# A change to a kernel

A Trainium2 kernel in raw Bass. Each change is traced through the code before it is run; then its result is given, and at the end why.

## The inputs

From the reference program:

~~~python
D_MODEL = 1024
BATCH = 1
SEQ = 512
DEPTH = 1
HEAD_DIM = 64
RWKV_WIDTH = D_MODEL // 2
RWKV_HEADS = RWKV_WIDTH // HEAD_DIM
DECAY_LORA = 64
ICLR_LORA = 64
RWKV_GN_EPS = 64e-5
NSA_WIDTH = D_MODEL // 4
NSA_HEADS = NSA_WIDTH // HEAD_DIM
N_BRANCH = 3
CMP_BLOCK = 32
CMP_STRIDE = 16
SEL_BLOCK = 64
SEL_TOPK = 16
WINDOW = 512
MEM_LEN = 256
MEM_WIDTH = D_MODEL // 4
MEM_HEADS = 4
MEM_HEAD_DIM = MEM_WIDTH // MEM_HEADS
MIX_WIDTH = RWKV_WIDTH + NSA_WIDTH + MEM_WIDTH
ROPE_THETA = 500000.0
ROPE_DIM = HEAD_DIM // 4
Q_BLOCK = 128
NORM_EPS = 1e-6
NEG_INF = -1e30
FORCE_SCORE = 1e4
RWKV_SIZES = (RWKV_WIDTH, RWKV_WIDTH, RWKV_WIDTH, RWKV_WIDTH, DECAY_LORA, ICLR_LORA)
NSA_SIZES = (NSA_WIDTH, NSA_WIDTH, NSA_HEADS * N_BRANCH) + (HEAD_DIM,) * 6
MEM_SIZES = (MEM_WIDTH, MEM_WIDTH)
RWKV_COLS = sum(RWKV_SIZES)
NSA_COLS = sum(NSA_SIZES)
MEM_COLS = sum(MEM_SIZES)
IN_COLS = RWKV_COLS + NSA_COLS + MEM_COLS
DEPTH_2 = 2
CHUNK = 64
QBLOCK = 128
EPS = 1e-6
SB_DH = 64
def setup_inputs(seed=0):
    out = dict(first_inputs(seed))
    for name, value in second_inputs(seed + 1).items():
        if name != "x":
            out[name + "_2"] = value
    return out
def setup_inputs(seed=0):
    import zlib
    import numpy as np
    out = dict(_drawn_inputs(seed))
    spreads = {}
    factors = {'rwkv_w_up': 8.0,
     'rwkv_k_k': 3.803,
     'rwkv_ln_w': 3.191,
     'rwkv_ln_b': 6.769,
     'nsa_gate_b': 4.463,
     'nsa_out_g': 2.962,
     'mem_out_g': 2.835,
     'ev_norm_2': 3.02,
     'diff_lq1_2': 8.0,
     'diff_subln_2': 5.265,
     'mla_g_cq_2': 8.0,
     'mla_g_ckv_2': 8.0,
     'od_norm_2': 6.231,
     'xa_norm_2': 8.0,
     'xa_mem_norm_2': 8.0,
     'final_norm_2': 2.845}
    for name, (base, spread) in spreads.items():
        noise = np.random.default_rng([zlib.crc32(name.encode()), seed]).standard_normal(out[name].shape)
        drawn = base * np.exp(spread * noise) if base else spread * noise
        out[name] = jnp.asarray(drawn.astype(out[name].dtype))
    for name, factor in factors.items():
        out[name] = (out[name] * factor).astype(out[name].dtype)
    return out
~~~

## The kernel

This version passes the check below. Parts that the changes do not touch are left out, as marked.

~~~python
from contextlib import ExitStack
from itertools import zip_longest
import concourse.bass as bass
from concourse import mybir
F32 = mybir.dt.float32
F32R = mybir.dt.float32r
ALU = mybir.AluOpType
ACT = mybir.ActivationFunctionType
AX = mybir.AxisListType.X
P = 128
T = 512
ND = 8
# ... lines 13 to 24 left out
def offsets(cols):
    at, out = 0, {}
# ... lines 27 to 35 left out
        self.at, self.release = {}, {}
# ... lines 37 to 44 left out
    def tell(self, eng, *key, frees=None):
        self.n[eng] += 1
        self.at[eng, key] = self.n[eng]
        if frees is not None:
            self.release[frees] = (eng, key)
        return self.sems[eng], 1
    def also(self, eng, *key):
        self.at[eng, key] = self.n[eng]
    def done(self, eng, *key):
        return self.sems[eng], 0 if self.counting else self.at[eng, key]
    def own(self, eng):
        return self.sems[eng], self.n[eng]
# ... lines 57 to 62 left out
        self.which, self.turn = which, 0
    def take(self, *key, bank=None):
        if bank is None:
            bank = self.which[self.turn % len(self.which)]
            self.turn += 1
        self.prev[key], self.holder[bank], self.where[key] = self.holder.get(bank), key, bank
        return self.banks[bank]
    def clear(self, *key):
        prev = self.prev[key]
        if prev is None or self.counting:
            return self.sems["pe"], 0
        return self.done(self.release[prev][0], *self.release[prev][1])
    def bank(self, *key):
        return self.banks[self.where[key]]
# ... lines 77 to 89 left out
    def take(self, *args, **kwargs):
        return self
# ... lines 92 to 102 left out
def r3(ap, n):
    return ap.rearrange("p (j q) -> p j q", j=n)
def wide(ap, n):
    return ap.unsqueeze(1).to_broadcast([128, n, ap.shape[1]])
def mm(pe, out, lhsT, rhs, start, stop):
    return pe.matmul(out, lhsT, rhs, start=start, stop=stop, skip_group_check=True)
def tr(pe, M, out, in_):
    n = in_.shape[0]
    return pe.transpose(out, in_, M.C("ident")[0:n, 0:n])
def round_unit(K, M, a, u):
# ... lines 113 to 115 left out
    a.activation(M.wr[u % 3][:, 0:1024], M.raw[u % 4], ACT.Copy).then_inc(*K.tell("act", "hi", u))
# ... lines 117 to 129 left out
def dense(K, M, pe, key, name, unit, hi, lo, nk=8, m=(0, 128), n=T, wk=0, fresh=None, same=None, last=True):
# ... lines 131 to 143 left out
        done = mm(pe, out, w_lo, hi[k], False, k == nk - 1)
# ... lines 145 to 148 left out
def split_hi(K, M, a, name, i, src, hi, gcol, width=T):
    a.activation(hi, src, ACT.Copy, scale=gcol).then_inc(*K.tell("act", *name, "hi", i))
# ... lines 151 to 154 left out
def square(K, a, name, i, src, acc, tmp, scale=1.0):
    if i >= 3:
        a.wait_ge(*K.done("dve", *name, "sum", i - 2))
    a.activation(tmp[i % 2] if i else acc, src, ACT.Square, scale=scale).then_inc(*K.tell("act", *name, "sq", i))
def add_square(K, v, name, i, acc, tmp):
    v.wait_ge(*K.done("act", *name, "sq", i))
    if i:
        v.wait_ge(*K.own("dve"))
        v.tensor_tensor(acc, acc, tmp[i % 2], ALU.add).then_inc(*K.tell("dve", *name, "sum", i))
def stats_tensor(K, M, pe, name, acc, n=T, last=7, ones="ones"):
# ... lines 165 to 170 left out
    mm(pe, b[:, 0:n], M.C(ones), acc, True, True).then_inc(*K.tell("pe", *name, "ss"))
# ... lines 172 to 174 left out
    K.table = "log"
def rsqrt(K, a, name, dst, src, scale, bias, frees):
    log_table(K, a)
    a.activation(dst, src, ACT.Ln, bias=bias, scale=scale).then_inc(*K.tell("act", *name, "ln", frees=frees))
    a.wait_ge(*K.own("act"))
    a.activation(dst, dst, ACT.Exp, scale=-0.5).then_inc(*K.tell("act", *name, "R"))
def stats_scalar(K, M, a, name, R, d, n=T):
    a.wait_ge(*K.done("pe", *name, "ss"))
    rsqrt(K, a, name, R, K.bank(*name, "ss")[:, 0:n], 1.0 / d, M.PV("eps6"), (*name, "ss"))
def tanh(K, a, out, in_, scale=1.0, bias=0.0):
    K.table = "exp"
    return a.activation(out, in_, ACT.Tanh, scale=scale, bias=bias)
def evac(K, M, v, key, dst, R, m=128, scale=None):
# ... lines 188 to 195 left out
def turn_tensor(K, M, pe, key, src, m=128):
# ... lines 197 to 200 left out
        done = tr(pe, M, b[:, j * m:j * m + m], src[0:m, j * 128:j * 128 + 128])
    done.then_inc(*K.tell("pe", *key, "t"))
def turn_scalar(K, a, key, dst, m=128):
    a.wait_ge(*K.done("pe", *key, "t"))
    a.activation(dst, K.bank(*key, "t")[:, 0:4 * m], ACT.Copy).then_inc(
# ... lines 206 to 210 left out
    def __init__(self, key, items, scale, ready, values, pr, pt, st, mask=None, first=True):
        self.key, self.items, self.scale, self.ready, self.values = key, items, scale, ready, values
        self.pr, self.pt, self.st, self.mask, self.first = pr, pt, st, mask, first
# ... lines 214 to 221 left out
def head_tensor(K, M, pe, h):
    end = len(h.items)
    for step in range(end + 2):
# ... lines 225 to 239 left out
        if n >= 0:
# ... lines 241 to 247 left out
            pe.wait_ge(*K.done("act", *h.key, "pt", n))
            cs = slice(item.i * 128, item.i * 128 + 128)
            for j in range(item.nk // 128):
                for hh in h.heads:
                    pt = h.place(h.pt, n, hh)
# ... lines 253 to 301 left out
def head_scalar(K, M, a, h):
    end = len(h.items)
    for step in range(end + 2):
# ... lines 305 to 315 left out
        if 0 <= n < end:
# ... lines 317 to 319 left out
            for g, group in enumerate(h.banks(n)):
                a.wait_ge(*K.done("pe", *h.key, "t", n, g))
                dst = h.pt[n % 2][0][:, 0:len(group) * nk] if len(group) > 1 else h.place(h.pt, n, group[0])
                a.activation(dst, K.bank(*h.key, "t", n, g)[:, 0:len(group) * nk], ACT.Copy).then_inc(
                    *K.tell("act", *h.key, "pt", n, frees=(*h.key, "t", n, g)))
        yield
def silu_scalar(K, a, key, src, tmp):
    a.wait_ge(*K.done("dve", *key))
    tanh(K, a, tmp, src, scale=0.5).then_inc(*K.tell("act", *key, "th"))
def silu_vector(K, v, key, src, tmp):
    v.wait_ge(*K.done("act", *key, "th"))
    v.tensor_scalar(tmp, tmp, 1.0, 0.5, ALU.add, ALU.mult).then_inc(*K.tell("dve", *key, "sg"))
    v.wait_ge(*K.own("dve"))
    v.tensor_tensor(src, tmp, src, ALU.mult).then_inc(*K.tell("dve", *key, "silu"))
def block_norm_tensor(K, M, pe, key, sq):
# ... lines 335 to 337 left out
    mm(pe, b, M.C("blk"), sq, True, True).then_inc(*K.tell("pe", *key, "bn"))
def block_norm_square(K, a, key, y, sq):
    a.activation(sq, y, ACT.Square).then_inc(*K.tell("act", *key, "bsq"))
# ... lines 341 to 343 left out
def block_norm_vector(K, v, key, y, gcol, sq, gate):
# ... lines 345 to 348 left out
    v.tensor_tensor(y, y, gate, ALU.mult).then_inc(*K.tell("dve", *key, "Y"))
def memory_split_scalar(K, M, a, name, mem, gname, hi, acc, tmp, which=range(ND)):
# ... lines 351 to 354 left out
def memory_split_vector(K, M, v, name, mem, gname, hi, lo, acc, tmp, which=range(ND)):
# ... lines 356 to 358 left out
def memory_tensor(K, M, pe, name, wname, n, hi, lo, acc, tmp):
    first = True
    for a in range(0, n, 2):
        for u in (a, a + 1):
# ... lines 363 to 365 left out
            first = False
            yield
        for u in (a, a + 1):
# ... lines 369 to 371 left out
            pe.wait_ge(*K.clear(*name, "vt", u))
# ... lines 373 to 375 left out
            done.then_inc(*K.tell("pe", *name, "vt", u))
def memory_vector(K, M, v, name, n, kap, R, tmp):
    for a in range(0, n, 2):
# ... lines 379 to 384 left out
        for u in (a, a + 1):
            weight_lo(K, M, v)
            if u >= 2:
                v.wait_ge(*K.done("pe", *name, "vt", u - 2))
            evac(K, M, v, (*name, "v", u), tmp[u % 2][:, 0:256], R)
            yield
def memory_scalar(K, M, a, name, n, vap, R):
    first = True
    for a0 in range(0, n, 2):
        for u in (a0, a0 + 1):
# ... lines 395 to 397 left out
            first = False
            yield
        for u in (a0, a0 + 1):
# ... lines 401 to 403 left out
            a.wait_ge(*K.done("pe", *name, "vt", u))
            a.activation(vap(0, u), b[:, 0:128], ACT.Copy).then_inc(*K.tell("act", *name, "vt0", u))
            a.activation(vap(1, u), b[:, 128:256], ACT.Copy).then_inc(
                *K.tell("act", *name, "vt", u, frees=(*name, "vt", u)))
N0, M0 = ("n", 0), ("m", 0)
def start_tensor(K, M, pe):
# ... lines 410 to 412 left out
    mm(pe, b[:, 0:2], M.C("ones")[0:64, :], M.ls[0:64, 0:2], True, True).then_inc(*K.tell("pe", "lam"))
def start_vector(K, M, v):
# ... lines 415 to 424 left out
    v.tensor_scalar(M.omm, M.PV("mu", 0, 17), -1.0, 1.0, ALU.mult, ALU.add).then_inc(*K.tell("dve", "omm"))
# ... lines 426 to 456 left out
def shifted_vector(K, M, v, key, mu, raw_t, dst):
    evac(K, M, v, key, raw_t, M.first.R)
# ... lines 459 to 461 left out
    v.scalar_tensor_tensor(out=dst[:, 1:T], in0=raw_t[:, 0:T - 1], scalar=M.PV("mu", mu), in1=dst[:, 1:T],
                           op0=ALU.mult, op1=ALU.add).then_inc(*K.tell("dve", *key, "mix"))
def lora_tensor(K, M, pe):
    g = M.first
    dense(K, M, pe, ("wd",), "w_in", 29, M.hi[0], M.lo[0], fresh=N0)
    stats_tensor(K, M, pe, N0, g.x_acc)
def lora_vector(K, M, v):
    g = M.first
# ... lines 470 to 476 left out
def lora_scalar(K, M, a):
    g = M.first
# ... lines 479 to 484 left out
def half(x):
    return slice(x * 64, x * 64 + 64)
def masks_vector(K, M, v):
    v.wait_ge(*K.landed("rm", 3))
    for tile in M.lm2:
        masks = r3(tile, 4)
        v.tensor_copy(masks[64:128, :, 0:64], masks[64:128, :, 64:128]).then_inc(*K.tell("dve", "masks"))
# ... lines 492 to 497 stand in the diff
        for h in range(2):
            K.take(*k, "s4", c, h)
            pe.wait_ge(*K.clear(*k, "s4", c, h))
        if c == 0:
            pe.wait_ge(*K.done("dve", *k, "bh"))
        for z, src in enumerate((L.k, L.a)):
            for h in range(2):
                done = mm(pe, K.bank(*k, "s4", c, h)[:, z * 256:z * 256 + 256],
                          src[half(h), c * 128:c * 128 + 128], L.KR(c)[half(h), :], z == 0, True)
# ... lines 507 to 509 left out
    for h in range(2):
        K.take(*k, "ti", h)
        pe.wait_ge(*K.clear(*k, "ti", h))
    for c, h, q in QUARTERS:
        at = c * 128 + q * 64
# ... lines 515 to 520 stand in the diff
        pe.wait_ge(*K.clear(*k, "X", l))
        pe.wait_ge(*K.done("dve", *k, "T", l - 1))
        for c in range(4):
            done = tr(pe, M, b[:, c * 128:c * 128 + 128], L.T[:, c * 128:c * 128 + 128])
        done.then_inc(*K.tell("pe", *k, "X", l))
# ... lines 526 to 528 left out
        for c, h, q in QUARTERS:
            done = mm(pe, K.bank(*k, "z", l, q)[half(h), c * 64:c * 64 + 64],
                      L.S4[c][h][half(q), 256 + q * 64:320 + q * 64],
                      L.T[half(q), c * 128 + h * 64:c * 128 + h * 64 + 64], c == 0, True)
# ... lines 533 to 537 left out
        pe.wait_ge(*K.done("act", *k, "X", l))
        pe.wait_ge(*K.done("dve", *k, "z", l))
        for c, h, q in QUARTERS:
            if l < 5 or q == 0:
                done = mm(pe, K.bank(*k, "t", l, h)[half(q), c * 64:c * 64 + 64],
# ... lines 543 to 548 stand in the diff
        K.take(*k, "th", h)
        pe.wait_ge(*K.clear(*k, "th", h))
    for c, h, q in QUARTERS:
        at = c * 128 + q * 64
        done = mm(pe, K.bank(*k, "th", h)[half(h), at:at + 64], L.Xt[half(h), at:at + 64],
                  L.Z[half(h), q * 256 + c * 64:q * 256 + c * 64 + 64], c == 0 and q == 0, True)
# ... lines 555 to 559 left out
    for c in range(4):
        for h in range(2):
            at = c * 128 + h * 64
            done = mm(pe, b[64:128, at:at + 64], L.S4[c][h][0:64, 320:384], L.T[0:64, at:at + 64],
# ... lines 564 to 568 left out
    for c in range(4):
        done = tr(pe, M, b[:, c * 128:c * 128 + 128], L.TH[:, c * 128:c * 128 + 128])
# ... lines 571 to 576 left out
    for c in range(4):
        for h in range(2):
            at = c * 128 + h * 64
            done = mm(pe, b[0:64, at:at + 64], L.Z[64:128, at:at + 64],
                      L.XF[64:128, 2 * at + 64:2 * at + 128], c == 0 and h == 0, True)
    done.then_inc(*K.tell("pe", *k, "x12"))
    yield
def inverse_vector(K, M, v, k, L):
    sh = M.first
    if L.after is not None:
        v.wait_ge(*K.done("pe", *L.after))
    for c in range(4):
        for h in range(2):
            v.wait_ge(*K.done("pe", *k, "s4", c))
            v.tensor_tensor(L.S4[c][h], K.bank(*k, "s4", c, h), sh.m512, ALU.mult).then_inc(
# ... lines 592 to 597 left out
    F4 = r3(L.XF, 8)
    v.wait_ge(*K.done("pe", *k, "ti"))
    v.wait_ge(*K.own("dve"))
    for h in range(2):
        v.tensor_tensor(T4[:, :, h, :], r3(K.bank(*k, "ti", h)[:, 0:256], 4), wide(sh.lm(7), 4), ALU.mult).then_inc(
            *K.tell("dve", *k, "ti", h, frees=(*k, "ti", h)))
    v.wait_ge(*K.own("dve"))
    v.tensor_tensor(r3(L.T, 8), r3(L.T, 8), wide(sh.eye, 8), ALU.add).then_inc(*K.tell("dve", *k, "T", 0))
    v.memset(F4[64:128, :, 0:64], 0.0).then_inc(*K.tell("dve", *k, "XF0"))
    yield
    for l in range(1, 6):
        v.wait_ge(*K.done("pe", *k, "z", l))
        for q in range(2):
            v.tensor_tensor(r3(L.Z[:, q * 256:q * 256 + 256], 4), r3(K.bank(*k, "z", l, q)[:, 0:256], 4),
                            wide(sh.lm(l), 4), ALU.mult).then_inc(*K.tell("dve", *k, "z", l, frees=(*k, "z", l, q)))
        if l == 5:
            v.wait_ge(*K.own("dve"))
            v.tensor_tensor(r3(L.Z, 8), r3(L.Z, 8), wide(sh.eye, 8), ALU.add).then_inc(*K.tell("dve", *k, "z", l))
        yield
        v.wait_ge(*K.done("pe", *k, "t", l))
        for h in range(2):
            b = r3(K.bank(*k, "t", l, h)[:, 0:256], 4)
            if l < 5:
                v.tensor_tensor(T4[:, :, h, :], T4[:, :, h, :], b, ALU.add).then_inc(
# ... lines 622 to 626 left out
    v.tensor_copy(L.Z[64:128, :], K.bank(*k, "z6")[64:128, :]).then_inc(*K.tell("dve", *k, "z6", frees=(*k, "z6")))
    yield
    v.wait_ge(*K.done("pe", *k, "x12"))
    v.tensor_copy(F4[0:64, :, 64:128], r3(K.bank(*k, "x12")[0:64, :], 8)).then_inc(
        *K.tell("dve", *k, "XF", frees=(*k, "x12")))
    yield
def inverse_scalar(K, M, a, k, L):
# ... lines 634 to 644 stand in the diff
    for h in range(2):
        a.activation(L.TH[half(h), :], K.bank(*k, "th", h)[half(h), :], ACT.Copy).then_inc(
            *K.tell("act", *k, "th", frees=(*k, "th", h)))
    yield
    F4 = r3(L.XF, 8)
    a.wait_ge(*K.done("pe", *k, "xd"))
    a.wait_ge(*K.done("dve", *k, "XF0"))
    for q in range(2):
        a.activation(F4[half(q), :, half(q)], r3(K.bank(*k, "xd")[half(q), :], 8), ACT.Copy).then_inc(
# ... lines 654 to 659 stand in the diff
    yield
    pe.wait_ge(*K.done("act", "wd"))
    pe.wait_ge(*K.landed("lora", 1))
    for z, name in enumerate(("w", "a")):
        rows = slice(z * 64, z * 64 + 64)
        b = K.take(*k, name)
        pe.wait_ge(*K.clear(*k, name))
        mm(pe, b, sh.lora[rows, i * 128:i * 128 + 128], sh.wdad[rows, :], True, True).then_inc(
# ... lines 668 to 672 left out
    mm(pe, b, M.C("blk"), L.tmp, True, True).then_inc(*K.tell("pe", *k, "kn"))
# ... lines 674 to 679 left out
    pe.wait_ge(*K.clear(*k, "bon"))
    pe.wait_ge(*K.done("dve", *k, "rk"))
    mm(pe, b, M.C("blk"), L.tmp, True, True).then_inc(*K.tell("pe", *k, "bon"))
    for name, src, made in (("vt", L.v, "pv"), ("kt", L.k, "kh"), ("bt", L.a, "bh")):
# ... lines 684 to 748 stand in the diff
    if M.before[i] is not None:
        v.wait_ge(*K.done("pe", "rw", M.before[i], "var"))
    shifted_vector(K, M, v, (*k, "pk"), 4 + i, L.rt, L.k)
    v.wait_ge(*K.own("dve"))
# ... lines 753 to 755 left out
    for name, x in (("w", L.sg), ("a", L.a)):
        v.wait_ge(*K.done("act", *k, name))
        v.tensor_scalar(x, x, 1.0, 0.5, ALU.add, ALU.mult).then_inc(*K.tell("dve", *k, "sg" + name))
        if name == "w":
            v.wait_ge(*K.own("dve"))
            for c in range(4):
                cs = slice(c * 128, c * 128 + 128)
                v.tensor_tensor_scan(L.S[:, cs], M.C("ones"), L.sg[:, cs], 0.0, ALU.mult, ALU.add).then_inc(
                    *K.tell("dve", *k, "scan", c))
    s3 = r3(L.S, 4)
# ... lines 766 to 768 left out
    for c in range(4):
        cs = slice(c * 128, c * 128 + 128)
        v.tensor_scalar(L.S[:, cs], L.S[:, cs], st[:, c:c + 1], None, ALU.subtract).then_inc(
            *K.tell("dve", *k, "cen", c))
    v.wait_ge(*K.own("dve"))
    v.tensor_tensor(st[:, 4:7], s3[:, 0:3, 127], st[:, 1:4], ALU.add).then_inc(*K.tell("dve", *k, "gam"))
# ... lines 775 to 787 left out
    v.scalar_tensor_tensor(out=L.k, in0=L.tmp, scalar=1.0, in1=L.k, op0=ALU.add, op1=ALU.mult).then_inc(
# ... lines 789 to 798 left out
    for half, base in enumerate((L.kr0, L.kr1)):
        v4 = base.rearrange("p (c w q) -> p c w q", c=2, w=2)
        sl = slice(half * 256, half * 256 + 256)
        v.tensor_tensor(v4[:, :, 0, :], r3(L.kk[:, sl], 2), r3(L.Sx[:, sl], 2), ALU.mult).then_inc(
            *K.tell("dve", *k, "kx", half))
# ... lines 804 to 845 stand in the diff
    v.wait_ge(*K.own("dve"))
    v.scalar_tensor_tensor(out=y, in0=y, scalar=M.PV("ln_b", i), in1=L.v, op0=ALU.add, op1=ALU.add).then_inc(
        *K.tell("dve", *k, "yb"))
# ... lines 849 to 854 stand in the diff
    yield
    if i == 0:
        a.wait_ge(*K.done("dve", "a0h"))
    a.wait_ge(*K.done("dve", *k, "kk"))
    a.activation(L.tmp, L.kk, ACT.Square).then_inc(*K.tell("act", *k, "kk2"))
# ... lines 860 to 864 left out
    a.wait_ge(*K.done("dve", *k, "gam"))
    a.activation(st[:, 4:7], st[:, 4:7], ACT.Exp, scale=-DECAY_C).then_inc(*K.tell("act", *k, "gam"))
    a.wait_ge(*K.done("dve", *k, "Sx"))
    a.activation(L.Sx, L.Sx, ACT.Exp, scale=-DECAY_C).then_inc(*K.tell("act", *k, "Ex"))
    a.activation(L.sg, L.S, ACT.Exp, scale=DECAY_C).then_inc(*K.tell("act", *k, "E2"))
    a.wait_ge(*K.own("act"))
    a.activation(L.S, L.S, ACT.Exp, scale=-DECAY_C).then_inc(*K.tell("act", *k, "E"))
# ... lines 872 to 875 left out
    a.activation(L.tmp, L.tmp, ACT.Exp, scale=-0.5).then_inc(*K.tell("act", *k, "kn"))
# ... lines 877 to 880 left out
    yield
    for name, dst, scale in (("vt", L.vt, 1.0), ("kt", L.kt, 1.0), ("bt", L.bt, -1.0)):
        a.wait_ge(*K.done("pe", *k, name))
        a.activation(dst, K.bank(*k, name), ACT.Copy, scale=scale).then_inc(*K.tell("act", *k, name, frees=(*k, name)))
# ... lines 885 to 911 stand in the diff
    pe.wait_ge(*made)
    mm(pe, b, M.C(rot), src, True, True).then_inc(*K.tell("pe", *key, "rot"))
def rope_vector(K, v, key, src, dst, cos, sin, tmp, made=None):
    if made is not None:
# ... lines 916 to 918 left out
    v.tensor_tensor(dst, src, cos, ALU.mult).then_inc(*K.tell("dve", *key, "cos"))
# ... lines 920 to 922 left out
    v.tensor_tensor(dst, dst, tmp, ALU.add).then_inc(*K.tell("dve", *key, "rope"))
def nsa_tensor(K, M, pe):
# ... lines 925 to 932 left out
    for j in range(32):
        for z in range(2):
            pp = slice(z * 64, z * 64 + 64)
# ... lines 936 to 939 left out
    before = None
    for key, u, src in (("q0", 17, s.q[0]), ("q1", 18, s.q[1]), ("ks", 24, s.ks), ("kw", 25, s.kw), ("vsw", 26, s.tmp2)):
# ... lines 942 to 949 left out
        before = (key,), "rot_n", src, K.done("dve", key)
# ... lines 951 to 957 left out
    for z in range(2):
        K.take("cs", z)
        pe.wait_ge(*K.clear("cs", z))
# ... lines 961 to 966 left out
    done.then_inc(*K.tell("pe", "cs"))
# ... lines 968 to 970 left out
def nsa_vector(K, M, v):
# ... lines 972 to 976 left out
    for half in range(2):
        windows = s.kcv[:, half * 16:half * 16 + 496].rearrange("p (b r) -> p r b", b=31)
        pos = M.PV("pos", half * 16, 16).unsqueeze(2).to_broadcast([128, 16, 31])
        v.tensor_tensor(s.kexp[:, half * 496:half * 496 + 496].rearrange("p (r b) -> p r b", r=16), windows, pos,
                        ALU.add).then_inc(*K.tell("dve", "kexp"))
# ... lines 982 to 989 left out
    before = None
    for key, src, dst in (("q0", s.q[0], s.qr[0]), ("q1", s.q[1], s.qr[1]), ("ks", s.ks, s.ks), ("kw", s.kw, s.kw),
                          ("vsw", s.tmp2, None)):
# ... lines 993 to 1001 left out
        before = (key,), src, dst
# ... lines 1003 to 1007 left out
    v.tensor_copy(s.mask[:, 384:T], M.C("causal")).then_inc(*K.tell("dve", "mask"))
# ... lines 1009 to 1012 left out
    for tt in range(4):
        v.tensor_tensor(gl3[:, tt, :], gl3[:, tt, :], M.PV("gate_b", 0, 12), ALU.add).then_inc(
# ... lines 1015 to 1021 left out
    v.wait_ge(*K.done("pe", "cs"))
    for h in range(4):
        v.tensor_tensor(cp3[:, h * 4:h * 4 + 4, :], bv[h % 2][:, h * 4:h * 4 + 4, :], cma, ALU.add).then_inc(
            *K.tell("dve", "cs", h, frees=("cs", h % 2)))
    v.wait_ge(*K.done("act", "gl", "th"))
    v.tensor_scalar(s.gl[:, 0:48], s.gl[:, 0:48], 1.0, 0.5, ALU.add, ALU.mult).then_inc(*K.tell("dve", "gates"))
    v.wait_ge(*K.own("dve"))
    v.tensor_reduce(sc[:, 0:16], cp3, AX, ALU.max).then_inc(*K.tell("dve", "cs", "max"))
# ... lines 1030 to 1034 left out
    v.wait_ge(*K.done("act", "cs", "e"))
# ... lines 1036 to 1039 left out
    v.tensor_reduce(sc[:, 16:32], cp3, AX, ALU.add).then_inc(*K.tell("dve", "cs", "sum"))
    v.wait_ge(*K.own("dve"))
    v.tensor_scalar(sc[:, 16:32], sc[:, 16:32], 1e-30, None, ALU.max).then_inc(*K.tell("dve", "cs", "sum"))
    v.wait_ge(*K.own("dve"))
    v.reciprocal(sc[:, 16:32], sc[:, 16:32]).then_inc(*K.tell("dve", "cs", "rec"))
    gl4 = s.gl[:, 0:48].rearrange("p (t h b) -> p h t b", t=4, h=4)
    v.wait_ge(*K.own("dve"))
    v.tensor_tensor(r3(sc[:, 32:48], 4), r3(sc[:, 16:32], 4), gl4[:, :, :, 0], ALU.mult).then_inc(
# ... lines 1048 to 1052 left out
def nsa_scalar(K, M, a):
# ... lines 1054 to 1071 left out
    a.wait_ge(*K.done("dve", "cs", "sub"))
    a.activation(cp3, cp3, ACT.Exp, scale=0.125).then_inc(*K.tell("act", "cs", "e"))
# ... lines 1074 to 1127 left out
def nsa_heads_scalar(K, M, a, z):
    s = M.nsa
    for hh in range(2):
        h = 2 * z + hh
        a.wait_ge(*K.done("pe", "cpt", h))
        a.activation(s.pt[1][hh][0:31, 0:T], K.bank("cpt", h)[0:31, :], ACT.Copy).then_inc(
# ... lines 1134 to 1201 left out
def split_scalar(K, M, a, name, layer, hi):
    for i in range(ND):
        a.wait_ge(*K.done("dve", "Y", layer, i) if (layer, i) in M.by_dve else K.done("act", "Y", layer, i))
        a.activation(hi[i], M.Y[i], ACT.Copy).then_inc(*K.tell("act", *name, "hi", i))
def split_vector(K, M, v, name, hi, lo):
    for i in range(ND):
        v.wait_ge(*K.done("act", *name, "hi", i))
        v.tensor_tensor(lo[i], M.Y[i], hi[i].bitcast(F32), ALU.subtract).then_inc(*K.tell("dve", *name, "lo", i))
# ... lines 1210 to 1212 left out
def residual_tensor(K, M, pe, key, wname, u0, hi, lo, fresh=None):
    for u in range(ND):
        dense(K, M, pe, (*key, u), wname, u0 + u, hi, lo, fresh=fresh if u == 0 else None)
def residual_vector(K, M, v, key, nxt=None, squares=None):
    for u in range(ND):
        weight_lo(K, M, v)
        v.wait_ge(*K.done("pe", *key, u))
        v.tensor_tensor(M.X[u], M.X[u], K.bank(*key, u), ALU.add).then_inc(*K.tell("dve", *key, u, frees=(*key, u)))
# ... lines 1221 to 1225 left out
def residual_scalar(K, M, a, key, nxt=None, squares=None):
# ... lines 1227 to 1239 left out
def between_vector(K, M, v):
    g = M.between
    for u in range(ND):
        weight_lo(K, M, v)
        v.wait_ge(*K.done("pe", "r0", u))
        v.tensor_tensor(M.X[u], M.X[u], K.bank("r0", u), ALU.add).then_inc(*K.tell("dve", "r0", u, frees=("r0", u)))
# ... lines 1246 to 1275 left out
def project(K, M, v, key, dst, scale=None):
# ... lines 1277 to 1279 left out
    evac(K, M, v, key, dst, M.R, scale=scale)
def diff_tensor(K, M, pe, h, L):
# ... lines 1282 to 1288 left out
    for step in range(6):
# ... lines 1290 to 1301 left out
        if i >= 0:
# ... lines 1303 to 1305 left out
            pe.wait_ge(*K.done("act", *k, "pt", i))
# ... lines 1307 to 1322 left out
    mm(pe, b, M.C("ones"), L.sq, True, True).then_inc(*K.tell("pe", *k, "ss"))
    yield
    yield
def diff_vector(K, M, v, h, L):
# ... lines 1327 to 1331 left out
    if h < 2:
        v.wait_ge(*K.landed("cs", 4))
# ... lines 1334 to 1398 left out
    stats_tensor(K, M, pe, name, M.acc, last=n - 1)
# ... lines 1400 to 1409 left out
    stats_tensor(K, M, pe, MQ, M.acc, last=1)
# ... lines 1411 to 1413 left out
    stats_tensor(K, M, pe, MK, M.acc, last=0)
# ... lines 1415 to 1486 left out
def mla_scalar(K, M, a):
# ... lines 1488 to 1514 left out
    for h in range(4):
# ... lines 1516 to 1522 left out
        a.activation(s.pr[h % 2], K.bank("ukv", h), ACT.Copy).then_inc(*K.tell("act", "ukv", h, frees=("ukv", h)))
        yield
        a.wait_ge(*K.done("pe", "ukv", h, "t"))
        a.activation(s.vn[h], K.bank("ukv", h, "t"), ACT.Copy).then_inc(
# ... lines 1527 to 1543 left out
def mla_head_scalar(K, M, a, h, L):
    for n, _ in enumerate(head_scalar(K, M, a, mla_head(M, h, L))):
        if n == 5:
            a.wait_ge(*K.done("pe", "ml", h, "pv", 3))
            a.activation(M.Y[4 + h], K.bank("mlo", h), ACT.Copy).then_inc(*K.tell("act", "Y", 1, 4 + h, frees=("mlo", h)))
        yield
def even_layer(M, mla, head, diff):
    A, B, C = M.even.lanes
# ... lines 1552 to 1562 left out
def queries_tensor(K, M, pe, n, h, r, fresh=None):
# ... lines 1564 to 1567 left out
def queries_vector(K, M, v, n, h, fresh=None):
# ... lines 1569 to 1573 left out
def queries_scalar(K, M, a, n, h, fresh=None):
# ... lines 1575 to 1590 left out
def cross_scalar(K, M, a, n, h, L):
# ... lines 1592 to 1594 left out
    for step, _ in enumerate(head_scalar(K, M, a, cross_head(M, n, h, L))):
        if step == 5:
            a.wait_ge(*K.done("pe", "xh", n, h, "pv", 3))
            for z in range(2):
                a.activation(M.Y[2 * h + z], K.bank("xo", n, h, z), ACT.Copy).then_inc(
# ... lines 1600 to 1624 left out
def cross_layer(M, keys, head):
    A, B = M.cross.lanes
# ... lines 1627 to 1636 left out
def mlp_vector(K, M, v, n, r, nxt, squares=None):
# ... lines 1638 to 1652 left out
def mlp_scalar(K, M, a, n, r, nxt, squares=None):
    name = ("n", 3 + 3 * n)
    hi = M.hi[1 - r]
    for q in range(4):
        for u in range(ND):
# ... lines 1658 to 1662 left out
            a.activation(t, t, ACT.Square).then_inc(*K.tell("act", *key, "sq"))
# ... lines 1664 to 1666 left out
            a.activation(hi[u], t, ACT.Copy).then_inc(*K.tell("act", "h", n, q, "hi", u))
# ... lines 1668 to 1715 left out
def sb_vector(K, M, v, z, L):
# ... lines 1717 to 1728 left out
    for j in (3, 2, 1, 0):
        n = T - j * 128
        for hh in range(2):
            b, sp = K.bank(*k, "s", j, hh), L.sp[hh][j % 2]
            v.wait_ge(*K.done("act", *k, "ln", j, hh))
            v.scalar_tensor_tensor(out=sp[:, 0:n], in0=b[:, 0:n], scalar=0.0, in1=sp[:, 0:n], op0=ALU.max,
                                   op1=ALU.add).then_inc(*K.tell("dve", *k, "sp", j, hh))
        yield
        for hh in range(2):
            b, sp, old = K.bank(*k, "s", j, hh), L.sp[hh][j % 2], L.sp[hh][1 - j % 2]
            v.wait_ge(*K.done("pe", *k, "c", j, hh))
            v.tensor_tensor(b[:, 0:128], b[:, 0:128], M.C("sbm"), ALU.add).then_inc(*K.tell("dve", *k, "diag", j, hh))
            if 0 < j < 3:
                v.tensor_tensor(sp[:, 128:n], sp[:, 128:n], old[:, 0:n - 128], ALU.add).then_inc(
# ... lines 1743 to 1745 left out
    v.tensor_copy(M.Y[z], K.bank(*k, "o")).then_inc(*K.tell("dve", "Y", 4, z, frees=(*k, "o")))
# ... lines 1747 to 1792 left out
def sb_layer(M, sb):
    A, B, C = M.sb.lanes
# ... lines 1795 to 1875 left out
def load(K, s, name, dst, src):
    s.dma_start(dst, src).then_inc(*K.sent(name))
# ... lines 1878 to 1923 left out
LOADS = ["cst", "cs", "ncs", "mcs", "cmask", "w1", "rm", "lora", "out"] + [f"{k}{i}" for k in ("x", "mem") for i in range(8)] + [
    f"raw{i}" for i in range(4)]
TILES = 46
def build(nc, dram):
    with ExitStack() as ctx:
        def sb(name, cols, dt=F32):
            return ctx.enter_context(nc.sbuf_tensor(name, [P, cols], dt))[:, :]
        M = Memory()
        M.cst, M.pv, omm, st = sb("cst", CN), sb("pv", PN), sb("omm", 40), [sb(f"st{i}", 66) for i in range(16)]
        M.raw = [sb(f"raw{i}", 1024) for i in range(4)]
        M.wr = [sb(f"wr{i}", 2048, F32R) for i in range(3)]
        at = fence_address(nc.sbuf_base)
        sb("tiles", (TILES + 32) * T + 16)
        def tile(name, n, dt=F32):
            return nc.alloc_sbuf_tensor_at(name, [P, T], dt, offset=at + n * T * 4)[:, :]
# ... lines 1939 to 1942 left out
        def halves(ts):
            return [t[:, h * 256:h * 256 + 256] for t in ts for h in range(2)]
        M.C = lambda name: M.cst[:, COFF[name][0]:COFF[name][0] + COFF[name][1]]
        M.PV = lambda name, i=0, n=1: M.pv[:, POFF[name][0] + i:POFF[name][0] + i + n]
        M.omm, M.w0h, M.a0h, M.ls = omm[:, 0:17], omm[:, 17:21], omm[:, 21:25], omm[:, 25:31]
        M.two = omm[:, 31:39]
        M.X, M.Y = tiles("X", 0, 8), tiles("Y", 8, 8)
        M.hi = [[tile(f"hi{r}_{i}", plain(r, i), F32R) for i in range(ND)] for r in range(2)]
        M.lo = [[tile(f"lo{r}_{i}", plain(r, 8 + i), F32R) for i in range(ND)] for r in range(2)]
        M.mem_hi, M.mem_lo = [halves(x[0:4]) for x in M.hi], [halves(x[0:4]) for x in M.lo]
        M.R, M.acc, M.sq = tile("R", 16), tile("acc", 17), tiles("sq", 18, 2)
        M.by_dve = [(0, i) for i in range(8)] + [(1, i) for i in range(4)] + [(4, i) for i in range(8)]
# ... lines 1955 to 1961 stand in the diff
        stats, g.mem_tmp = halves([tile("mem_stats", plain(1, 10))]), halves([tile("mem_sq", plain(1, 11))])
        g.mem_acc, g.mem_R = stats
        g.mem_vtmp = tiles("mem_v", plain(1, 12), 2)
        g.x_acc, g.x_tmp, g.rt = tile("x_acc", 27), tiles("x_sq", 31, 2), tile("wd_raw", 33)
        kts, vts = tile("mem_kt", 44), tile("mem_vt", 45)
        g.kap = lambda u: kts[:, u * 256:u * 256 + 256]
        g.vap = lambda mt, u: vts[:, mt * 256 + u * 128:mt * 256 + u * 128 + 128]
        def pair_tiles(name, n, g_at, xf, s4, y, stats, after=None):
            L = Memory()
            L.S4 = [[tile(f"{name}S4_{c}{h}", s4[c * 2 + h]) for h in range(2)] for c in range(4)]
# ... lines 1972 to 1980 stand in the diff
                256 if which is None else which * 128 + 128)]
            L.st, L.after = stats, after
            return L
        A = [pair_tiles(f"ra{i}_", [*range(22, 32), 33, 35], 32, 33, range(0, 8), i, st[0]) for i in range(2)]
        late = ("rw", 3, "pg")
        B = pair_tiles("rb_", [plain(1, 8 + i) for i in range(8)] + [36, 37, 42, 38], 39, 20,
                       [plain(0, i) for i in range(8)], 2, st[1], late)
        C = pair_tiles("rc_", [plain(1, i) for i in range(8)] + [40, 41, 43, 44], 45, 42,
                       [plain(0, 8 + i) for i in range(8)], 3, st[12], late)
        M.rwkv, M.before = [*A, B, C], [None, 0, None, None]
# ... lines 1991 to 1995 left out
        s.kcv, s.ks, s.kw, s.vsw, s.cp = (tile("nsa_" + n, plain(1, 4 + i)) for i, n in enumerate(
            ("kcv", "ks", "kw", "vsw", "cp")))
        s.tmp, s.tmp2 = tile("nsa_tmp", plain(1, 14)), tile("nsa_tmp2", plain(1, 15))
        s.kexp = nc.alloc_sbuf_tensor_at("nsa_kexp", [P, 2 * T], F32, offset=at + plain(1, 2) * T * 4)[:, :]
        s.sq, s.pr = s.tmp2, [tiles("nsa_pra", 38, 2), tiles("nsa_prb", 40, 2)]
        s.pt = [tiles("nsa_pta", 42, 2), [tile("nsa_ptb0", plain(1, 0)), tile("nsa_ptb1", plain(1, 1))]]
        s.h, s.kc, s.vc, s.gl, s.sc, s.st = st[2:4], st[4], st[5], st[6], st[7], st[8:10]
        s = M.memh = Memory()
        s.q, s.st = tile("mem_q", plain(1, 9)), st[10:12]
        s.pr, s.pt = [[x] for x in tiles("mem_pr", plain(1, 10), 2)], [[x] for x in tiles("mem_pt", plain(1, 12), 2)]
# ... lines 2006 to 2014 left out
        A, B, C = s.lanes = Memory(), Memory(), Memory()
        A.pr, A.pt, A.st, A.bank = s.pr, [s.cos, s.sin], st[0:2], 5
        for L, name, at_, bank in ((B, "db_", list(range(39, 46)) + [plain(0, 3)], 6),
                                   (C, "dc_", [plain(0, i) for i in (4, 5, 6, 7, 11, 12, 13, 14)], 7)):
# ... lines 2019 to 2024 left out
        kt, vt = tiles("kt", 24, 4), tiles("vt", 28, 4)
# ... lines 2026 to 2029 left out
        for i, L in enumerate(s.lanes):
            L.pr, L.pt = tiles(f"x{i}_pr", 38 + 4 * i, 2), tiles(f"x{i}_pt", 40 + 4 * i, 2)
            L.st, L.banks = st[2 * i:2 * i + 2], (4 + 2 * i, 5 + 2 * i)
        M.mlp_tmp = tiles("mlp", 20, 4)
        s = M.sb = Memory()
        s.lanes = Memory(), Memory(), Memory()
        for L, name, at_ in zip(s.lanes, ("sa_", "sb_", "sc_"), (20, 32, plain(0, 0))):
# ... lines 2037 to 2041 left out
        K = Counts(sems, banks)
# ... lines 2043 to 2181 left out
~~~

## The check

Each version is built for the chip and then run in the instruction-level simulator with its race detector on. The run must end, and the outputs must be finite and agree with the reference within bounds. A version can fail by a data race, a semaphore race, a deadlock, NaN or inf, wrong values, a read of memory that it has not written, or a refusal by the build. The simulator fills memory that was never written with NaN and refuses most reads of bytes that still belong to an earlier tile.

## Change 1, to the kernel above

~~~diff
--- before.py
+++ after.py
@@ -492,6 +492,8 @@
     v.wait_ge(*K.own("dve"))
     for q in range(2):
         v.tensor_copy(M.first.eye[half(q), :], M.C("ident")[half(q), half(q)]).then_inc(*K.tell("dve", "eye"))
+    v.scalar_tensor_tensor(out=M.first.center, in0=r3(M.C("blk"), 2), scalar=-1.0 / 64, in1=r3(M.C("ident"), 2),
+                           op0=ALU.mult, op1=ALU.add).then_inc(*K.tell("dve", "center"))
 QUARTERS = [(c, h, q) for c in range(4) for h in range(2) for q in range(2)]
 def inverse_tensor(K, M, pe, k, L):
     for c in range(4):
@@ -515,6 +517,11 @@
         done = mm(pe, K.bank(*k, "ti", h)[half(q), c * 64:c * 64 + 64], L.KR(c, 0)[half(h), half(q)],
                   L.a[half(h), at:at + 64], c == 0, True)
     done.then_inc(*K.tell("pe", *k, "ti"))
+    b = K.take(*k, "kx")
+    pe.wait_ge(*K.clear(*k, "kx"))
+    for c in range(4):
+        done = tr(pe, M, b[:, c * 128:c * 128 + 128], L.KR(c, 0))
+    done.then_inc(*K.tell("pe", *k, "kx"))
     yield
     for l in range(1, 6):
         b = K.take(*k, "X", l)
@@ -543,6 +550,15 @@
                           L.Xt[half(h), c * 128 + q * 64:c * 128 + q * 64 + 64],
                           L.Z[half(h), q * 256 + c * 64:q * 256 + c * 64 + 64], c == 0, True)
         done.then_inc(*K.tell("pe", *k, "t", l))
+        if l == 1:
+            b = K.take(*k, "u")
+            pe.wait_ge(*K.clear(*k, "u"))
+            pe.wait_ge(*K.done("act", *k, "vt"))
+            for c in range(4):
+                for h in range(2):
+                    at = c * 128 + h * 64
+                    done = mm(pe, b[:, at:at + 64], L.S4[c][h][:, 0:128], L.vt[:, at:at + 64], at == 0, True)
+            done.then_inc(*K.tell("pe", *k, "u"))
         if l < 5:
             yield
     for h in range(2):
@@ -634,11 +650,14 @@
     silu_scalar(K, a, (*k, "pg", "mix"), L.g, L.rt)
     yield
     yield
+    columns_scalar(K, a, k, L, "kx")
     yield
     for l in range(1, 6):
         a.wait_ge(*K.done("pe", *k, "X", l))
         a.activation(L.Xt, K.bank(*k, "X", l), ACT.Copy).then_inc(*K.tell("act", *k, "X", l, frees=(*k, "X", l)))
         yield
+        if l == 1:
+            columns_scalar(K, a, k, L, "u")
         if l < 5:
             yield
     a.wait_ge(*K.done("pe", *k, "th"))
@@ -654,6 +673,12 @@
             *K.tell("act", *k, "xd", frees=(*k, "xd")))
     yield
     yield
+def columns_scalar(K, a, k, L, name):
+    a.wait_ge(*K.done("pe", *k, name))
+    for z in range(2):
+        to = L.KB[z].rearrange("p (j w q) -> p j w q", j=4, w=2)[:, :, 0 if name == "kx" else 1, :]
+        a.activation(to, r3(K.bank(*k, name)[:, z * 256:z * 256 + 256], 4), ACT.Copy).then_inc(
+            *K.tell("act", *k, name, frees=(*k, name)))
 def rwkv_tensor(K, M, pe, i, L):
     k, sh, hi, lo = ("rw", i), M.first, M.hi[0], M.lo[0]
     dense(K, M, pe, (*k, "pk"), "w_in", 5 + i, hi, lo)
@@ -684,65 +709,91 @@
         b = K.take(*k, name)
         pe.wait_ge(*K.clear(*k, name))
         pe.wait_ge(*(K.done("dve", *k, "pv", "mix") if name == "vt" else K.done("dve", *k, made)))
+        if name == "vt":
+            pe.wait_ge(*K.done("dve", "center"))
         for c in range(4):
-            done = tr(pe, M, b[:, c * 128:c * 128 + 128], src[:, c * 128:c * 128 + 128])
+            cs = slice(c * 128, c * 128 + 128)
+            if name == "vt":
+                done = mm(pe, r3(b[:, cs], 2), src[:, cs], sh.center, c == 0, True)
+            else:
+                done = tr(pe, M, b[:, cs], src[:, cs])
         done.then_inc(*K.tell("pe", *k, name))
     dense(K, M, pe, (*k, "pg"), "w_in", 13 + i, hi, lo)
     yield
     yield from inverse_tensor(K, M, pe, k, L)
-    for c in range(4):
-        cs = slice(c * 128, c * 128 + 128)
-        b = K.take(*k, "u", c)
-        pe.wait_ge(*K.clear(*k, "u", c))
-        if c == 0:
-            pe.wait_ge(*K.done("act", *k, "bt"))
-        if c:
-            pe.wait_ge(*K.done("dve", *k, "M", c - 1))
-            mm(pe, b[:, 0:128], L.KR(c, 0), L.M[:, 0:128], True, False)
+    pe.wait_ge(*K.done("act", *k, "u"))
+    pe.wait_ge(*K.done("dve", *k, "XF"))
+    for z in range(2):
+        b = K.take(*k, "ab", z)
+        pe.wait_ge(*K.clear(*k, "ab", z))
+        for j in range(4):
+            at = z * 512 + j * 128
+            done = mm(pe, b[:, j * 128:j * 128 + 128], L.XF[:, at:at + 128], L.KB[z][:, j * 128:j * 128 + 128],
+                      j == 0, True)
+        done.then_inc(*K.tell("pe", *k, "ab", z))
+    yield
+    pe.wait_ge(*K.done("act", *k, "bt"))
+    pe.wait_ge(*K.done("act", *k, "ab", 0))
+    state_tensor(K, pe, k, L, 0)
+    pe.wait_ge(*K.done("dve", *k, "ab", 1))
+    b = K.take(*k, "pt")
+    pe.wait_ge(*K.clear(*k, "pt"))
+    for c in (1, 2):
         for h in range(2):
-            done = mm(pe, b[:, h * 64:h * 64 + 64], L.S4[c][h][:, 0:128],
-                      L.vt[:, c * 128 + h * 64:c * 128 + h * 64 + 64], not c and h == 0, True)
-        done.then_inc(*K.tell("pe", *k, "u", c))
-        yield
-        b = K.take(*k, "xu", c)
-        pe.wait_ge(*K.clear(*k, "xu", c))
-        pe.wait_ge(*K.done("act", *k, "u", c))
-        if c == 0:
-            pe.wait_ge(*K.done("dve", *k, "XF"))
+            done = mm(pe, b[half(h), c * 64 - 64:c * 64], L.A(c, h), L.bt[:, c * 128 + h * 64:c * 128 + h * 64 + 64],
+                      c == 1, True)
+    done.then_inc(*K.tell("pe", *k, "pt"))
+    b = K.take(*k, "g")
+    pe.wait_ge(*K.clear(*k, "g"))
+    for c in (1, 2, 3):
         for h in range(2):
-            done = mm(pe, b[:, h * 64:h * 64 + 64], L.XF[:, c * 256 + h * 128:c * 256 + h * 128 + 128],
-                      L.M[:, 256 + h * 64:320 + h * 64], h == 0, True)
-        done.then_inc(*K.tell("pe", *k, "xu", c))
-        yield
-        b = K.take(*k, "y", c)
-        pe.wait_ge(*K.clear(*k, "y", c))
-        halves = [(b[h * 64:h * 64 + 64, 0:128], h, slice(h * 64, h * 64 + 64)) for h in range(2)]
-        if c:
-            for o, h, hs in halves:
-                mm(pe, o, L.M[:, hs], L.KR(c, 1), True, False)
-        for o, h, hs in halves:
-            mm(pe, o, L.vt[:, c * 128 + h * 64:c * 128 + h * 64 + 64], L.S4[c][h][:, 128:256], not c, False)
-        pe.wait_ge(*K.done("act", *k, "xu", c))
-        if c < 3:
-            b = K.take(*k, "m", c)
-            pe.wait_ge(*K.clear(*k, "m", c))
-            mm(pe, b[:, 0:128], L.kt[:, cs], L.vt[:, cs], True, False)
-            mm(pe, b[:, 0:128], L.bt[:, cs], L.M[:, 384:512], False, True).then_inc(*K.tell("pe", *k, "m", c))
-        for o, h, hs in halves:
-            done = mm(pe, o, L.M[:, 384 + h * 64:448 + h * 64], L.S4[c][h][:, 384:512], False, True)
-        done.then_inc(*K.tell("pe", *k, "y", c))
-        yield
-    b = K.take(*k, "mean")
-    pe.wait_ge(*K.clear(*k, "mean"))
-    pe.wait_ge(*K.done("act", *k, "y", 3))
-    mm(pe, b, M.C("blk"), M.Y[i], True, True).then_inc(*K.tell("pe", *k, "mean"))
+            done = mm(pe, b[half(h), c * 128 - 128:c * 128], L.A(c, h), L.S4[c][h][:, 384:512], c == 1, True)
+    done.then_inc(*K.tell("pe", *k, "g"))
+    yield
+    pe.wait_ge(*K.done("dve", *k, "pt"))
+    pe.wait_ge(*K.done("dve", *k, "M", 0))
+    state_tensor(K, pe, k, L, 1)
+    pe.wait_ge(*K.done("dve", *k, "G", 1))
+    outputs_tensor(K, pe, k, L, 0)
+    yield
+    pe.wait_ge(*K.done("dve", *k, "M", 1))
+    state_tensor(K, pe, k, L, 2)
+    yield
+    pe.wait_ge(*K.done("dve", *k, "G", 2))
+    pe.wait_ge(*K.done("dve", *k, "M", 2))
+    outputs_tensor(K, pe, k, L, 1)
     yield
     b = K.take(*k, "var")
     pe.wait_ge(*K.clear(*k, "var"))
-    pe.wait_ge(*K.done("act", *k, "y2"))
+    pe.wait_ge(*K.done("act", *k, "y", 1))
     mm(pe, b, M.C("blk"), L.tmp2, True, True).then_inc(*K.tell("pe", *k, "var"))
     yield
     yield
+def state_tensor(K, pe, k, L, c):
+    b = K.take(*k, "m", c)
+    pe.wait_ge(*K.clear(*k, "m", c))
+    for h in range(2):
+        at = slice(c * 128 + h * 64, c * 128 + h * 64 + 64)
+        mm(pe, b[half(h), 0:64], L.kt[:, at], L.vt[:, at], True, False)
+        done = mm(pe, b[half(h), 0:64], L.bt[:, at], L.B(c, h), False, not c)
+    if c:
+        for h in range(2):
+            done = mm(pe, b[half(h), 0:64], L.PT[half(h), c * 64 - 64:c * 64], L.M[half(h), c * 64 - 64:c * 64],
+                      False, True)
+    done.then_inc(*K.tell("pe", *k, "m", c))
+def outputs_tensor(K, pe, k, L, z):
+    b = K.take(*k, "y", z)
+    pe.wait_ge(*K.clear(*k, "y", z))
+    for c in (2 * z, 2 * z + 1):
+        out = [b[half(h), c % 2 * 128:c % 2 * 128 + 128] for h in range(2)]
+        for h in range(2):
+            mm(pe, out[h], L.vt[:, c * 128 + h * 64:c * 128 + h * 64 + 64], L.S4[c][h][:, 128:256], c % 2 == 0, False)
+        for h in range(2):
+            done = mm(pe, out[h], L.B(c, h), L.S4[c][h][:, 384:512], False, not c)
+        if c:
+            for h in range(2):
+                done = mm(pe, out[h], L.M[half(h), c * 64 - 64:c * 64], L.KR(c, 1)[half(h), :], False, True)
+    done.then_inc(*K.tell("pe", *k, "y", z))
 def rwkv_vector(K, M, v, i, L):
     k, sh, st = ("rw", i), M.first, L.st
     weight_lo(K, M, v)
@@ -804,42 +855,36 @@
         v.tensor_tensor(v4[:, :, 1, :], r3(L.r[:, sl], 2), r3(L.S[:, sl], 2), ALU.mult).then_inc(
             *K.tell("dve", *k, "rx", half))
     shifted_vector(K, M, v, (*k, "pv"), 8 + i, L.rt, L.v)
+    if i == 0:
+        masks_vector(K, M, v)
     yield
     v.wait_ge(*K.done("pe", *k, "vt"))
     v.wait_ge(*K.own("dve"))
     v.tensor_tensor(L.v, L.v, K.bank(*k, "bon"), ALU.mult).then_inc(*K.tell("dve", *k, "bon", frees=(*k, "bon")))
     weight_lo(K, M, v)
     shifted_vector(K, M, v, (*k, "pg"), 12 + i, L.rt, L.g)
-    if i == 0:
-        masks_vector(K, M, v)
     yield
     yield from inverse_vector(K, M, v, k, L)
-    for c in range(4):
-        yield
-        yield
-        if c < 3:
-            b = K.bank(*k, "m", c)
-            v.wait_ge(*K.done("pe", *k, "m", c))
-            if c:
-                v.wait_ge(*K.own("dve"))
-                v.tensor_tensor(L.M[:, 128:256], L.M[:, 0:128], b[:, 0:128], ALU.add).then_inc(
-                    *K.tell("dve", *k, "m", c, frees=(*k, "m", c)))
-                v.wait_ge(*K.own("dve"))
-                v.scalar_tensor_tensor(out=L.M[:, 0:128], in0=L.M[:, 128:256], scalar=st[:, 4 + c:5 + c],
-                                       in1=M.C("blk"), op0=ALU.mult, op1=ALU.mult).then_inc(
-                    *K.tell("dve", *k, "M", c))
-            else:
-                v.wait_ge(*K.done("act", *k, "E"))
-                v.scalar_tensor_tensor(out=L.M[:, 0:128], in0=b[:, 0:128], scalar=st[:, 4 + c:5 + c],
-                                       in1=M.C("blk"), op0=ALU.mult, op1=ALU.mult).then_inc(
-                    *K.tell("dve", *k, "M", c, frees=(*k, "m", c)))
-        yield
+    v.wait_ge(*K.done("pe", *k, "ab", 1))
+    v.tensor_copy(L.AB[1], K.bank(*k, "ab", 1)).then_inc(*K.tell("dve", *k, "ab", 1, frees=(*k, "ab", 1)))
+    yield
+    state_vector(K, v, k, L, 0)
+    v.wait_ge(*K.done("pe", *k, "pt"))
+    v.tensor_tensor(r3(L.PT, 2), r3(K.bank(*k, "pt")[:, 0:128], 2), wide(sh.eye, 2), ALU.add).then_inc(
+        *K.tell("dve", *k, "pt", frees=(*k, "pt")))
+    v.wait_ge(*K.done("pe", *k, "g"))
+    b = K.bank(*k, "g")
+    v.tensor_tensor(L.KR(1, 1), L.KR(1, 1), b[:, 0:128], ALU.add).then_inc(*K.tell("dve", *k, "G", 1))
+    r = r3(L.kr1, 4)[:, 1::2, :]
+    v.tensor_tensor(r, r, r3(b[:, 128:384], 2), ALU.add).then_inc(*K.tell("dve", *k, "G", 2, frees=(*k, "g")))
+    yield
+    state_vector(K, v, k, L, 1)
+    yield
+    state_vector(K, v, k, L, 2)
+    yield
+    yield
+    yield
     y = M.Y[i]
-    v.wait_ge(*K.done("pe", *k, "mean"))
-    v.scalar_tensor_tensor(out=y, in0=K.bank(*k, "mean"), scalar=-1.0 / 64, in1=y, op0=ALU.mult,
-                           op1=ALU.add).then_inc(*K.tell("dve", *k, "yc", frees=(*k, "mean")))
-    yield
-    yield
     v.wait_ge(*K.done("act", *k, "var", "R"))
     v.scalar_tensor_tensor(out=y, in0=y, scalar=M.PV("ln_w", i), in1=L.tmp2, op0=ALU.mult, op1=ALU.mult).then_inc(
         *K.tell("dve", *k, "yw"))
@@ -849,6 +894,12 @@
     v.wait_ge(*K.own("dve"))
     v.tensor_tensor(y, y, L.g, ALU.mult).then_inc(*K.tell("dve", "Y", 0, i))
     yield
+def state_vector(K, v, k, L, c):
+    v.wait_ge(*K.done("pe", *k, "m", c))
+    if c == 0:
+        v.wait_ge(*K.done("act", *k, "gam"))
+    v.tensor_scalar(L.M[:, c * 64:c * 64 + 64], K.bank(*k, "m", c)[:, 0:64], L.st[:, 4 + c:5 + c], None,
+                    ALU.mult).then_inc(*K.tell("dve", *k, "M", c, frees=(*k, "m", c)))
 def rwkv_scalar(K, M, a, i, L):
     k, st = ("rw", i), L.st
     weight_hi(K, M, a)
@@ -885,27 +936,24 @@
     weight_hi(K, M, a)
     yield
     yield from inverse_scalar(K, M, a, k, L)
-    for c in range(4):
-        cs = slice(c * 128, c * 128 + 128)
-        a.wait_ge(*K.done("pe", *k, "u", c))
-        a.activation(L.M[:, 256:384], K.bank(*k, "u", c)[:, 0:128], ACT.Copy).then_inc(
-            *K.tell("act", *k, "u", c, frees=(*k, "u", c)))
-        yield
-        a.wait_ge(*K.done("pe", *k, "xu", c))
-        a.activation(L.M[:, 384:512], K.bank(*k, "xu", c)[:, 0:128], ACT.Copy).then_inc(
-            *K.tell("act", *k, "xu", c, frees=(*k, "xu", c)))
-        yield
-        a.wait_ge(*K.done("pe", *k, "y", c))
-        a.activation(M.Y[i][:, cs], K.bank(*k, "y", c)[:, 0:128], ACT.Copy).then_inc(
-            *K.tell("act", *k, "y", c, frees=(*k, "y", c)))
-        yield
-    a.wait_ge(*K.done("dve", *k, "yc"))
-    a.activation(L.tmp2, M.Y[i], ACT.Square).then_inc(*K.tell("act", *k, "y2"))
+    a.wait_ge(*K.done("pe", *k, "ab", 0))
+    a.activation(L.AB[0], K.bank(*k, "ab", 0), ACT.Copy).then_inc(*K.tell("act", *k, "ab", 0, frees=(*k, "ab", 0)))
+    yield
+    yield
+    outputs_scalar(K, M, a, k, i, L, 0)
+    yield
+    yield
+    outputs_scalar(K, M, a, k, i, L, 1)
     yield
     a.wait_ge(*K.done("pe", *k, "var"))
     rsqrt(K, a, (*k, "var"), L.tmp2, K.bank(*k, "var"), 1.0 / 64, M.PV("gneps"), (*k, "var"))
     yield
     yield
+def outputs_scalar(K, M, a, k, i, L, z):
+    a.wait_ge(*K.done("pe", *k, "y", z))
+    b, to = K.bank(*k, "y", z)[:, 0:256], slice(z * 256, z * 256 + 256)
+    a.activation(L.tmp2[:, to], b, ACT.Square).then_inc(*K.tell("act", *k, "y", z))
+    a.activation(M.Y[i][:, to], b, ACT.Copy).then_inc(*K.tell("act", *k, "yc", z, frees=(*k, "y", z)))
 def rope_tensor(K, M, pe, key, rot, src, made):
     b = K.take(*key, "rot")
     pe.wait_ge(*K.clear(*key, "rot"))
@@ -1955,7 +2003,7 @@
         g = M.first = Memory()
         g.R, g.m512, M.lm2, g.lora, g.wdad = M.R, tile("m512", 17), tiles("lm", 18, 2), tile("lora", 20), tile("wdad", 21)
         g.lm = lambda l: M.lm2[l // 4][:, l % 4 * 128:l % 4 * 128 + 64]
-        g.eye = M.lm2[0][:, 64:128]
+        g.eye, g.center = M.lm2[0][:, 64:128], r3(M.lm2[1], 4)[:, 0:2, 64:128]
         g.mem = halves([tile(f"mem0_{n}", n) for n in (28, 29, 30, 34)])
         g.mem_hi, g.mem_lo = (halves([tile(f"mem{n}{i}", at_ + i, F32R) for i in range(4)]) for n, at_ in (
             ("hi", 8), ("lo", 12)))
@@ -1972,9 +2020,14 @@
             roles = ("k", "a", "sg", "S", "Sx", "kk", "v", "kr0", "kr1", "tmp", "r", "rt")
             L.k, L.a, L.sg, L.S, L.Sx, L.kk, L.v, L.kr0, L.kr1, L.tmp, L.r, L.rt = (
                 tile(name + role, n[j]) for j, role in enumerate(roles))
-            L.Xt, L.M, L.vt, L.kt, L.bt, L.T, L.Z, L.tmp2 = (
+            L.Xt, L.M, L.vt, L.kt, L.bt, L.T, L.Z, L.tmp2, pt = (
                 tile(name + role, n[j]) for j, role in ((0, "X"), (2, "M"), (3, "vt"), (4, "kt"), (5, "bt"), (9, "T"),
-                                                        (11, "Z"), (0, "tmp2")))
+                                                        (11, "Z"), (1, "tmp2"), (11, "PT")))
+            L.KB, L.AB = ([tile(name + role + str(z), n[j]) for z, j in enumerate(js)] for role, js in (
+                ("KB", (2, 1)), ("AB", (0, 9))))
+            L.PT = pt[:, 0:128]
+            L.A, L.B = (lambda c, h, w=w: L.AB[c // 2].rearrange("p (j w q) -> p j w q", j=4, w=2)[:, c % 2 * 2 + h, w, :]
+                        for w in range(2))
             L.g, L.TH = tile(name + "g", g_at), M.Y[y]
             L.XF = nc.alloc_sbuf_tensor_at(name + "XF", [P, 2 * T], F32, offset=at + xf * T * 4)[:, :]
             L.KR = lambda c, which=None: (L.kr0, L.kr1)[c // 2][:, c % 2 * 256 + (which or 0) * 128:c % 2 * 256 + (
~~~

### Trace

1. Inventory, in diff order.
- `masks_vector` adds `center` (spare columns of `lm2[1]`).
- `inverse_tensor` adds banks "kx" and "u".
- `inverse_scalar` adds two `columns_scalar` calls, which fill `KB[0..1]`.
- `rwkv_tensor`: "vt" becomes a matmul by `center`. The serial u/xu/y/m loop and "mean" go. Banks "ab" 0..1, "m" 0..2, "pt", "g", "y" 0..1 come in.
- `rwkv_vector`: `masks_vector` moves up one segment. `AB[1]`, `PT`, the "G" adds and `state_vector` are new.
- `rwkv_scalar`: `AB[0]` and `outputs_scalar` are new.
- Allocation: `tmp2` moves from n[0] to n[1]; KB is at n[2] and n[1]; AB is at n[0] and n[9]; PT is at n[11].

2. Does `center` destroy a mask? It is `r3(M.lm2[1], 4)[:, 0:2, 64:128]`, columns 64:128 and 192:256. `lm(l)` reads only l%4*128 to +64, so lm(4..7) lie at 0, 128, 256 and 384. The fold copy reads the upper columns of partitions 64:128 first, and `v.wait_ge(*K.own("dve"))` stands between that copy and the new write. Shapes are [128,2,64] throughout, all SBUF starting at partition 0. The value is I - blk/64.

3. Is centring V enough to replace "mean"? `src.T @ center` subtracts each head's mean from each row of V. B, M and Y are linear in V, so Y comes out centred. The raw `L.v` still feeds the "bon" product, after `done("pe", *k, "vt")`. In the "vt" bank only c=0 starts; c=1..3 write fresh columns whose bits are clear, so they overwrite. PE waits for "center" and for "pv","mix". DVE issues masks directly after pv, with only the "rm" landing wait in front.

4. Layout of KB. The kx bank has columns c*128+h*64. For z=1 columns 256:512 are c=2,3, and r3(...,4) gives j=c%2*2+h. The "u" bank has the same order, with lhsT `S4[c][h][:, 0:128]` and rhs `vt`, as in the removed code. The destination `[:, :, w, :]` is [128,4,64], matching its source. "ab" uses `at = z*512 + j*128`, equal to the old c*256+h*128. For c=3,h=1, z=1 and j=3 give 896 both ways. So A = X·kx^T and B = X·u.

5. Is KB written too early? `KB[1]` covers `L.a`, read by the bt transposes, the s4 matmuls and the ti matmuls. All precede "kx" on PE, and matmuls complete in program order, so `a.wait_ge(*K.done("pe", *k, "kx"))` covers them. `KB[0]` covers `sg`, the E2 factor. PE already waited for DVE "bh" in the s4 loop. Whether a DVE read of sg follows "bh" lies in omitted lines; the printed later DVE multiplies read kk, Sx, r and S.

6. AB and M. `AB[0]` covers k and Xt. Xt's last reader is "th", before "ab",0 on PE. `AB[1]` covers T, whose readers through z6 also precede ab. `L.M` shares n[2] with `KB[0]`: its first write waits for pe "m",0, issued after both ab groups. M writes columns 0:64, 64:128 and 128:192 of all partitions, and later reads name just those. PT covers Z; x12 reads Z before "pt" on PE, and DVE waits for "pt".

7. Algebra. The old XU = X(kx^T M + u) = A·M + B. The next state is γ(M + kt^T vt + bt^T B + bt^T A M). The pt matmul gives A^T bt; adding `eye` gives PT, and PT^T M = M + bt^T A M. The -1 of bt rides on bt, as before. Output: M^T rx + XU^T S + vt^T S4[128:256] = M^T(rx + A^T S) + B^T S + vt^T S4[128:256]. The g columns for c=1 are 0:128, added to KR(1,1). `r3(L.kr1, 4)[:, 1::2, :]` are blocks 1 and 3, KR(2,1) and KR(3,1), paired with g 128:384. Right.

8. Trips of the state. c=0: B(0) from `AB[0]`, M columns 0:64 scaled by st[4]. c=1: B(1), PT 0:64, M 0:64, st[5]. c=2: B(2) from `AB[1]`, already waited for, PT 64:128, M 64:128, st[6]. Outputs for c=3 use M 128:192 after `done("dve", *k, "M", 2)` and "G",2. `state_vector` waits for act "gam", which makes st[4:7].

9. Do start flags clear a partial sum? In "m" each head starts in its own half (quadrants 0-1 or 2-3), then accumulates there. In "y" only even c starts, once per half, before either head's accumulation; c odd uses columns 128:256, whose bits are clear. "pt" and "g" start only at c==1, once per half. The Trainium skill's PSUM page says `first_mm` clears the bank × written quadrants, so no open sum in the other half is touched. Row tiles of M·PT for h=0 and h=1 write different quadrants of the bank.

10. Semaphores and banks. Each taken key has a release: kx and u by act (second tell last), ab by act or dve, m, pt and g by dve, y by act "yc". Could three takes in one segment starve a small ring? m0 waits for the ab release, pt for the next, g possibly for dve "M",0, which needs pe "m",0 and act "gam", both told earlier. Segment counts after the inverse: PE ab | m0,pt,g | m1,y0 | m2 | y1 | var. ACT ab0 | - | y0 | - | y1 | rsqrt. DVE ab1 | M0,PT,G | M1 | M2 | - | - | yw. Every producer is in the same or an earlier segment. In the inverse, ACT "u" falls in the second half of l=1, like PE's; the s4 yields are omitted, so the alignment of "kx" there is not fully visible.

11. `tmp2` at n[1]. ACT squares into it after pe "y",0; its predecessor `KB[1]` was last read by ab 1. "var" waits for act "y",1, the second square, which covers the first. rsqrt overwrites after pe "var". DVE reads Y and tmp2 after "var","R", later on ACT than both "yc" copies. The next user of lane A is i=1, whose ACT writes to `L.a` fall in omitted lines after `done("dve", *k, "kk")`; that count implies the earlier DVE "yw" if pair 1 follows pair 0 on DVE, as the shared k/tmp2 tile of the old layout required.

12. Name check: `rwkv_vector` has a loop variable `half`, shadowing the function. The new vector lines there call no `half(...)`; the slices in `rwkv_tensor` and its helpers use the global. The default `w=w` in the A/B lambdas binds each value.

13. Later phases reuse lane B and C tiles. Their waits are omitted, so whether the longer life of n[1] is covered cannot be seen; nothing printed breaks it. Scaled products A^T bt stay in fp32, and M carries the inverse scale.

14. Weighing: no printed line leads to a failure. The riskiest access is `KB[1]` over `L.a`, then tmp2 there; it is closed by the wait on pe "kx" after the ti matmuls. Residual risk sits in the omitted waits of the following phase, as a race. The forecast is a pass.

Verdict before the run: it passes the check (chance of passing: 80 in 100).

### Result

The version passed the check. It also gave the right result on a Trainium2 chip.

## Why change 1 passed

A near version failed with a data race:

~~~text
RaceCondition: Single-core race (core 0)
WRITE(ra0_XF_162) without proper synchronization with prior op WRITE(ra0_KB0_157) which is Activation instruction #80, but this WRITE is only synchronized with Activation instructions through #75.
Prior Instruction I-15939 : ACT Activation wait:S[s_pe]>=43 out=[dt.float32@ra0_KB0_157_set:[[512, 128], [128, 4], [1, 64]]] in=[dt.float32@ps1_set:[[512, 128], [1, 256]], 0, 1, 0] func=ActivationFunctionType.Copy  update:S[s_act]++1
Current Instruction I-12299 : DVE Memset out=[dt.float32@ra0_XF_162_set+65536:[[1024, 64], [128, 8], [1, 64]]] mode=Const constant=0  update:S[s_dve]++1
~~~

From that version to this one:

~~~diff
--- before.py
+++ after.py
@@ -2023,7 +2023,7 @@
             L.Xt, L.M, L.vt, L.kt, L.bt, L.T, L.Z, L.tmp2, pt = (
                 tile(name + role, n[j]) for j, role in ((0, "X"), (2, "M"), (3, "vt"), (4, "kt"), (5, "bt"), (9, "T"),
-                                                        (11, "Z"), (10, "tmp2"), (11, "PT")))
+                                                        (11, "Z"), (1, "tmp2"), (11, "PT")))
             L.KB, L.AB = ([tile(name + role + str(z), n[j]) for z, j in enumerate(js)] for role, js in (
-                ("KB", (10, 1)), ("AB", (0, 9))))
+                ("KB", (2, 1)), ("AB", (0, 9))))
             L.PT = pt[:, 0:128]
             L.A, L.B = (lambda c, h, w=w: L.AB[c // 2].rearrange("p (j w q) -> p j w q", j=4, w=2)[:, c % 2 * 2 + h, w, :]
~~~

The rule comes from the code. `KB[0]` is filled by `columns_scalar` ("kx", then "u") and read by the "ab" matmuls as the partner of `L.XF`, so the two must not share bytes. `XF` is `[P, 2 * T]` and spans two tiles: 33 and 34 in lane A, 20 and 21 in B, 42 and 43 in C. The passing line `("KB", (2, 1))` puts `KB[0]` on the `sg` slot, which is 24 in lane A, `plain(1, 10)` in lane B and `plain(1, 2)` in lane C. In lane A that is outside `XF`; the definition of `plain` is left out, so for B and C the printed lines do not show the address.

The near version used index 10, which is 33 in lane A and 43 in C. The message names the pair: the ACT copy into `ra0_KB0` (64-wide blocks, step 128, the "kx" half) and the DVE memset of `XF`, offset 65536 = 64 rows of 1024, that is `v.memset(F4[64:128, :, 0:64], 0.0)`. That memset follows waits on pe "ti" and on DVE itself; nothing there waits for act "kx". Ordering alone would not have helped, since `XF` and `KB[0]` are both operands of "ab". Moving to n[2] is safe for the later `L.M` too: its first write waits for pe "m",0, issued after "ab". `tmp2` at n[1] likewise follows the last read of `KB[1]`.

The trace in hindsight. The forecast was right. Steps 5 and 6 decided most of it: they take the new tiles against `L.a`, `sg`, `Xt`, `T`, `Z` and `L.M`, and the recounts hold. The gap is that no step compares `KB`, `AB` or `PT` with the two tiles of `XF`, the overlap that broke the near version; for lane A the printed slot lists were enough to check it, while B and C also need the omitted definition of `plain`. Steps 5, 10, 11 and 13 rested partly on left-out lines: reads of `sg` after "bh", the segment of "kx", the reuse of lane A by pair 1, and the waits of the following phase. The pass settles these for the simulator, and the chip gave the right result.

To carry over. When scratch tiles are placed by slot index in a shared list, compare each new tile's address in every lane with double-width buffers allocated outside that list, over the whole time both are live.
